# A change to a kernel

A Trainium2 kernel in Tile for eight cores. Each change is traced through the code before it is run; then its result is given, and at the end why.

## The inputs

From the reference program:

~~~python
D_MODEL = 1024
BATCH = 1
SEQ = 2048
DEPTH = 1
HEAD_DIM = 64
HEADS_PER_GROUP = 8
DILATION_GROUPS = ((128, 1), (512, 4), (2048, 16))
N_GROUPS = len(DILATION_GROUPS)
ATTN_QKV_WIDTH = N_GROUPS * HEADS_PER_GROUP * HEAD_DIM
ATTN_OUT_WIDTH = HEADS_PER_GROUP * HEAD_DIM
BAND_BLOCK = 128
ROPE_THETA = 10000.0
LRU_WIDTH = 1024
LRU_BLOCKS = 16
LRU_BLOCK_WIDTH = LRU_WIDTH // LRU_BLOCKS
CONV_WIDTH = 4
LRU_C = 8.0
N_BRANCHES = 2
SPLIT_SIZES = (ATTN_QKV_WIDTH, ATTN_QKV_WIDTH, ATTN_QKV_WIDTH, ATTN_OUT_WIDTH,
               LRU_WIDTH, LRU_WIDTH, N_BRANCHES * D_MODEL)
IN_WIDTH = sum(SPLIT_SIZES)
SPLIT_POINTS = [int(v) for v in np.cumsum(SPLIT_SIZES)[:-1]]
DEEPNORM_ALPHA = (2.0 * DEPTH) ** 0.25
DEEPNORM_BETA = (8.0 * DEPTH) ** -0.25
LN_EPS = 1e-5
NEG_INF = -1e30
kernel_name = "hybrid_dilated_attn_rglru_deepnorm"
~~~

The reference program's inputs, by name, type and shape, before any split over the cores:

~~~text
x: bfloat16 [1, 2048, 1024]
w_in: bfloat16 [1, 1024, 9216]
b_in: bfloat16 [1, 9216]
conv_w: bfloat16 [1, 4, 1024]
conv_b: bfloat16 [1, 1024]
lru_wr: bfloat16 [1, 16, 64, 64]
lru_br: bfloat16 [1, 1024]
lru_wi: bfloat16 [1, 16, 64, 64]
lru_bi: bfloat16 [1, 1024]
lru_lambda: bfloat16 [1, 1024]
w_attn_proj: bfloat16 [1, 512, 1024]
w_lru_proj: bfloat16 [1, 1024, 1024]
w_out: bfloat16 [1, 1024, 1024]
b_out: bfloat16 [1, 1024]
ln_gain: bfloat16 [1, 1024]
ln_bias: bfloat16 [1, 1024]
~~~

## The kernel

This version passes the check below.

~~~python
import numpy as np
import ml_dtypes
from concourse import mybir
import concourse.bass as bass
from concourse.kernels.custom_comms.mesh import tile_mesh_allgather_device, tile_mesh_alltoall_device
from concourse.libnrt import PhysicalAddress, get_dma_mask_from_physical, logical_to_physical_core_id
GRP = [list(range(8))]
BF = mybir.dt.bfloat16
F32 = mybir.dt.float32
A = mybir.AluOpType
AF = mybir.ActivationFunctionType
AX = mybir.AxisListType
S = 2048
HS = 1024
NB = ml_dtypes.bfloat16
ALPHA = 2.0 ** 0.25
MESH = ("core_a", "core_b", "hbm")
def input_shard_spec():
    return {
        "lru_wr": (None, MESH, None, None),
        "lru_wi": (None, MESH, None, None),
        "conv_w": (None, None, MESH),
        "conv_b": (None, MESH),
        "lru_br": (None, MESH),
        "lru_bi": (None, MESH),
        "lru_lambda": (None, MESH),
    }
def _tables():
    j = np.arange(32, dtype=np.float64)
    inv = (10000.0 ** (-(j.astype(np.float32)) / np.float32(32))).astype(np.float32)
    ang = np.arange(S, dtype=np.float32)[None, :] * inv[:, None]
    cos = np.cos(ang.astype(np.float64))
    sin = np.sin(ang.astype(np.float64))
    p = np.arange(128)
    cosT = cos[p % 32]
    sinT = sin[p % 32] * np.where((p % 64) < 32, -1.0, 1.0)[:, None]
    NEG = -1e30
    q = np.arange(128)[:, None]
    k = np.arange(128)[None, :]
    prev = np.where(q <= k, 0.0, NEG)
    diag = np.where(q >= k, 0.0, NEG)
    qi = (np.arange(128) % 64)[:, None]
    m2a = np.where(qi >= np.arange(64)[None, :], 0.0, NEG)
    m2b = np.where(qi + 64 >= k, 0.0, NEG)
    mask = np.concatenate([prev, diag, m2a, m2b], axis=1)
    ident = np.eye(128)
    return cosT.astype(NB), sinT.astype(NB), mask.astype(NB), ident.astype(NB)
class Weave:
    def __init__(self):
        self.i = 0
        self.side = []
    def add(self, gen, n, start, end):
        self.side.append([gen, n, 0, start, end])
    def drain(self, gen):
        for s in self.side:
            if s[0] is gen:
                for _ in gen:
                    pass
                s[2] = s[1]
    def tick(self):
        for s in list(self.side):
            gen, n, done, a, b = s
            want = n * min(1.0, max(0.0, (self.i - a) / (b - a)))
            while s[2] < want:
                try:
                    if next(gen) == "wait":
                        break
                    s[2] += 1
                except StopIteration:
                    s[2] = n + 10 ** 6
    def finish(self):
        for s in self.side:
            for _ in s[0]:
                pass
def kernel(tc, ins, outs):
    nc = tc.nc
    out = outs[0]
    cosT, sinT, maskT, identT = _tables()
    cos_d = nc.inline_tensor(cosT, name="cos_tab")
    sin_d = nc.inline_tensor(sinT, name="sin_tab")
    mask_d = nc.inline_tensor(maskT, name="mask_tab")
    id_d = nc.inline_tensor(identT, name="id_tab")
    pid = nc.sync.partition_id()
    pida = nc.scalar.partition_id()
    w_in = ins["w_in"][0]
    b_in = ins["b_in"][0]
    x = ins["x"][0]
    from contextlib import ExitStack
    with ExitStack() as st:
        P = st.enter_context(tc.sbuf_pool(name="per", bufs=1))
        W2 = st.enter_context(tc.sbuf_pool(name="w2", bufs=2))
        W3 = st.enter_context(tc.sbuf_pool(name="w3", bufs=3))
        PS = st.enter_context(tc.psum_pool(name="ps", bufs=2))
        DR = st.enter_context(tc.tile_pool(name="dr", bufs=1, space=bass.MemoryType.DRAM))
        BIG = st.enter_context(tc.sbuf_pool(name="big", bufs=10))
        st.enter_context(tc.manual_schedule(engines={mybir.EngineType.SP, mybir.EngineType.Pool}))
        dma = nc.sync.dma_start
        adma = nc.scalar.dma_start
        gdma = nc.gpsimd.dma_start
        xown = P.tile([128, 2, 1024], BF, name="xown")
        ident = P.tile([128, 128], BF, name="ident")
        Wm = P.tile([128, 8, 896], BF, name="Wm")
        brow = P.tile([29, 128], BF, name="brow")
        bnat = P.tile([128, 256], BF, name="bnat")
        mask = P.tile([128, 448], BF, name="mask")
        bd = P.tile([128, 2, 128], BF, name="bd")
        xo = P.tile([128, 2, 8, 128], BF, name="xo")
        wqk = w_in[:, 0:3072].rearrange("(k p) (t g c) -> p t g k c", p=128, t=2, g=3)
        wvv = w_in[:, 3072:5120].rearrange("(k p) (g c) -> p g k c", p=128, g=4)
        wug = w_in[:, 5120:7168].rearrange("(k p) (g c) -> p g k c", p=128, g=2)
        bqk = b_in[0:3072].rearrange("(t g c) -> t g c", t=2, g=3)
        def wload(eng, dst, n, src, after=None):
            w = src.shape[3]
            for g in range(n):
                d = eng(out=Wm[:, :, dst + g * w:dst + (g + 1) * w], in_=src[:, g])
                if after is not None:
                    tc.add_manual_dep(d.ins, after.ins.name,
                                      mybir.DependencyInfo(mybir.DependencyClass.Sync, mybir.DependencyReason.DATA),
                                      reason="gather first")
        dma(out=ident[:], in_=id_d[:])
        dma(out=xown[:, 0, :], in_=x[bass.ds(pid * 128, 128), :])
        wload(dma, 0, 2, wqk[:, 0, 0:2, :, bass.ds(pid * 64, 64)])
        wload(dma, 128, 2, wqk[:, 1, 0:2, :, bass.ds(pid * 64, 64)])
        adma(out=brow[0:2, :].rearrange("t (g c) -> t g c", g=2), in_=bqk[:, 0:2, bass.ds(pida * 64, 64)])
        for t in range(2):
            adma(out=brow[2:3, t * 64:(t + 1) * 64], in_=bqk[t:t + 1, 2, bass.ds(pida * 64, 64)])
        adma(out=brow[3:5, :], in_=b_in[5120:7168].rearrange("(g c) -> g c", g=2)[:, bass.ds(pida * 128, 128)])
        adma(out=brow[13:29, :], in_=b_in[7168:9216].rearrange("(t p) -> t p", p=128))
        adma(out=brow[9:13, :], in_=ins["conv_w"][0])
        for c, nm in ((5, "conv_b"), (6, "lru_br"), (7, "lru_bi"), (8, "lru_lambda")):
            adma(out=brow[c:c + 1, :], in_=ins[nm][:, :])
        adma(out=bnat[:].rearrange("p (g c) -> p g c", g=4),
             in_=b_in[3072:5120].rearrange("(g c) -> g c", g=4)[:, bass.ds(pida * 64, 64)].partition_broadcast(128))
        nc.vector.memset(bd[:], 0.0)
        for i, nm in enumerate(("lru_wr", "lru_wi")):
            for b in range(2):
                adma(out=bd[b * 64:(b + 1) * 64, i, b * 64:(b + 1) * 64], in_=ins[nm][0, b])
        hstate = P.tile([128, 1], F32, name="hstate")
        nc.vector.memset(hstate[:], 0.0)
        VN = P.tile([128, 16, 4, 65], BF, name="VN")
        nc.gpsimd.memset(VN[:, :, :, 64:65], 1.0)
        uraw = P.tile([128, 3 + S], BF, name="uraw")
        nc.gpsimd.memset(uraw[:, 0:3], 0.0)
        X = [[BIG.tile([128, 8, 4, 128], BF, name="big") for kh in range(2)] for h in range(2)]
        def own_transposed(h):
            pt = PS.tile([128, 1024], BF, name="tr")
            for k in range(8):
                nc.tensor.transpose(pt[:, k * 128:(k + 1) * 128], xown[:, h, k * 128:(k + 1) * 128], ident[:])
            nc.vector.tensor_copy(xo[:, h, 0:4, :].rearrange("p k t -> p (k t)"), pt[:, 0:512])
            last = nc.vector.tensor_copy(xo[:, h, 4:8, :].rearrange("p k t -> p (k t)"), pt[:, 512:1024])
            with tc.collective(replica_groups=GRP, shared_outs=[X[h][0][:], X[h][1][:]], sems=2, stream=f"x{h}") as cc:
                for kh in range(2):
                    inc = cc.remote_dma_broadcast_einops(
                        X[h][kh][:].rearrange("p r k t -> p r (k t)"),
                        xo[:, h, kh * 4:kh * 4 + 4, :].rearrange("p k t -> p (k t)"),
                        remote_sem=cc.sems[kh], repeat="R p f -> S p R f")
                for kh in range(2):
                    cc.wait_inc(cc.sems[kh], inc, acquire=[X[h][kh][:]])
            return last
        evac0 = own_transposed(0)
        cosb, sinb = [], []
        def load_tab(eng, h):
            cos = W2.tile([128, HS], BF, name="cos", bufs=1)
            sin = W2.tile([128, HS], BF, name="sin", bufs=1)
            eng(out=cos[:], in_=cos_d[:, h * HS:(h + 1) * HS])
            eng(out=sin[:], in_=sin_d[:, h * HS:(h + 1) * HS])
            cosb.append(cos)
            sinb.append(sin)
        wload(dma, 640, 1, wvv[:, 0:1, :, bass.ds(pid * 64, 64)], after=evac0)
        wload(dma, 704, 3, wvv[:, 1:4, :, bass.ds(pid * 64, 64)])
        load_tab(dma, 0)
        def load_mid():
            wload(dma, 384, 2, wug[:, :, :, bass.ds(pid * 128, 128)])
        def load_late():
            dma(out=xown[:, 1, :], in_=x[bass.ds(pid * 128 + HS, 128), :])
            dma(out=mask[:], in_=mask_d[:])
            wload(dma, 256, 2, wqk[:, :, 2, :, bass.ds(pid * 64, 64)])
        ptb = PS.tile([128, 1024], BF, name="tr")
        nc.tensor.transpose(ptb[:, 0:29], brow[:], ident[0:29, 0:29])
        bcol = P.tile([128, 29], F32, name="bcol")
        nc.vector.tensor_copy(bcol[:], ptb[:, 0:29])
        hb = P.tile([128, 29], F32, name="hb")
        nc.vector.tensor_scalar(out=hb[:], in0=bcol[:], scalar1=0.5, scalar2=None, op0=A.mult)
        sp = P.tile([128, 6], F32, name="sp")
        nc.scalar.activation(sp[:, 0:1], bcol[:, 8:9], AF.Abs)
        nc.scalar.activation(sp[:, 1:2], sp[:, 0:1], AF.Exp, scale=-1.0)
        nc.scalar.activation(sp[:, 2:3], sp[:, 1:2], AF.Ln, bias=1.0)
        nc.vector.tensor_scalar(out=sp[:, 3:4], in0=bcol[:, 8:9], scalar1=-1.0, scalar2=0.0, op0=A.mult, op1=A.max)
        nc.vector.tensor_tensor(out=sp[:, 3:4], in0=sp[:, 3:4], in1=sp[:, 2:3], op=A.add)
        nc.vector.tensor_scalar(out=sp[:, 4:5], in0=sp[:, 3:4], scalar1=4.0, scalar2=None, op0=A.mult)
        nc.vector.tensor_scalar(out=sp[:, 5:6], in0=sp[:, 3:4], scalar1=-4.0, scalar2=None, op0=A.mult)
        QT = P.tile([128, S], BF, name="QT")
        KT = P.tile([128, S], BF, name="KT")
        Q2 = P.tile([64, S], BF, name="Q2")
        K2 = P.tile([64, S], BF, name="K2")
        V1 = P.tile([128, 4, 4, 65], BF, name="V1")
        V2 = P.tile([128, 16, 65], BF, name="V2")
        scrV = DR.tile([2, S, 65], BF, name="scrV")
        gatD = [DR.tile([7, 128, 1024], BF, name=f"gat{h}") for h in range(2)]
        scrO1 = DR.tile([S, 34], F32, name="scrO1")
        scrO2 = DR.tile([S, 34], F32, name="scrO2")
        wg = [BIG.tile([128, 8, 512], BF, name="big") for c in range(4)]
        WV = Weave()
        bulk = []
        later = []
        ready = set()
        def tick():
            WV.i += 1
            if bulk and WV.i >= 7:
                o, i_ = bulk.pop(0)
                dma(out=o, in_=i_)
            for f in list(later):
                if f[0] <= WV.i:
                    later.remove(f)
                    f[1]()
            WV.tick()
        SG, GA = {}, {}
        def mm_T(ps, h, ti, c, ks):
            for k in ks:
                nc.tensor.matmul(ps[:].rearrange("p (r t) -> p r t", r=4), Wm[:, k, ti * 128:(ti + 1) * 128],
                                 X[h][k // 4][:, c * 4:c * 4 + 4, k % 4, :], start=(k == 0), stop=(k == 7))
        def new_mm():
            return PS.tile([128, 512], F32, name="mm", bufs=3)
        def rope_start(h, ti, raw):
            rot = W2.tile([128, HS], BF, name="rot")
            for b in range(2):
                dma(out=rot[b * 64:b * 64 + 32, :], in_=raw[b * 64 + 32:b * 64 + 64, :])
                dma(out=rot[b * 64 + 32:b * 64 + 64, :], in_=raw[b * 64:b * 64 + 32, :])
            def fin():
                t0 = h * HS
                cos, sin = cosb[h], sinb[h]
                t1 = W2.tile([128, HS], BF, name="t1", bufs=1)
                nc.vector.tensor_tensor(out=t1[:], in0=raw[:], in1=cos[:], op=A.mult)
                nc.vector.tensor_tensor(out=rot[:], in0=rot[:], in1=sin[:], op=A.mult)
                if ti < 2:
                    d = (QT, KT)[ti]
                    nc.vector.tensor_tensor(out=d[:, t0:t0 + HS], in0=t1[:], in1=rot[:], op=A.add)
                else:
                    nc.vector.tensor_tensor(out=Q2[:, t0:t0 + HS], in0=t1[0:64], in1=rot[0:64], op=A.add)
                    nc.vector.tensor_tensor(out=K2[:, t0:t0 + HS], in0=t1[64:128], in1=rot[64:128], op=A.add)
                if ti > 0:
                    ready.add(("qk" if ti == 1 else "q2", h))
            later.append((WV.i + 2, fin))
        def evac_raw(raw, ti, c, ps):
            nc.scalar.activation(raw[:, c * 512:(c + 1) * 512], ps[:], AF.Identity, bias=bcol[:, ti:ti + 1])
        def new_raw():
            return W2.tile([128, HS], BF, name="raw", bufs=2)
        def proj_qk(h, ti):
            raw = new_raw()
            for c in range(2):
                ps = new_mm()
                mm_T(ps, h, ti, c, range(8))
                evac_raw(raw, ti, c, ps)
                if c == 1:
                    rope_start(h, ti, raw)
                tick()
        def proj_first():
            raws = [new_raw(), new_raw()]
            pss = {}
            todo = [(0, 0), (0, 1), (1, 0)]
            for t in todo:
                pss[t] = new_mm()
                mm_T(pss[t], 0, t[0], t[1], range(4))
            for t in todo:
                mm_T(pss[t], 0, t[0], t[1], range(4, 8))
                evac_raw(raws[t[0]], t[0], t[1], pss[t])
                if t == (0, 1):
                    rope_start(0, 0, raws[0])
                    load_mid()
                tick()
            ps = new_mm()
            mm_T(ps, 0, 1, 1, range(8))
            evac_raw(raws[1], 1, 1, ps)
            rope_start(0, 1, raws[1])
            load_late()
            tick()
        def proj_u(h):
            t0 = h * HS
            for c in range(2):
                ps = new_mm()
                mm_T(ps, h, 3, c, range(8))
                nc.scalar.activation(uraw[:, 3 + t0 + c * 512:3 + t0 + (c + 1) * 512], ps[:], AF.Identity,
                                     bias=bcol[:, 3:4])
                tick()
        def proj_g(h):
            sg = W2.tile([128, HS], BF, name="sg")
            tg = W2.tile([128, HS], BF, name="tg", bufs=1)
            SG[h] = sg
            for c in range(2):
                sl = slice(c * 512, (c + 1) * 512)
                ps = new_mm()
                mm_T(ps, h, 4, c, range(8))
                nc.scalar.activation(sg[:, sl], ps[:], AF.Identity, bias=bcol[:, 4:5])
                nc.scalar.activation(tg[:, sl], ps[:], AF.Tanh, bias=hb[:, 4:5], scale=0.5)
                if c == 1:
                    def fin():
                        nc.vector.tensor_scalar(out=tg[:], in0=tg[:], scalar1=0.5, scalar2=0.5, op0=A.mult, op1=A.add)
                        nc.vector.tensor_tensor(out=sg[:], in0=sg[:], in1=tg[:], op=A.mult)
                        ready.add(("g", h))
                    later.append((WV.i + 2, fin))
                tick()
        def proj_v(h):
            t0 = h * HS
            bn = bnat[:].rearrange("p (g d) -> p g d", g=4)
            for t in range(8):
                ps = new_mm()
                for k in range(8):
                    nc.tensor.matmul(ps[:, 0:256], X[h][k // 4][:, t, k % 4, :], Wm[:, k, 640:896],
                                     start=(k == 0), stop=(k == 7))
                nc.vector.tensor_tensor(out=VN[:, h * 8 + t, :, 0:64], in0=ps[:, 0:256].rearrange("p (g d) -> p g d", g=4),
                                        in1=bn, op=A.add)
                if t % 2 == 1:
                    if t == 7:
                        for g in (1, 2):
                            gdma(out=scrV[g - 1, t0:t0 + HS, :].rearrange("(t p) f -> p t f", p=128),
                                 in_=VN[:, h * 8:h * 8 + 8, g, :])
                        for n in range(2 * h, 2 * h + 2):
                            gdma(out=V1[:, n, :, :], in_=scrV[0, n * 512:(n + 1) * 512, :].rearrange("(m r) f -> m r f", r=4))
                        gdma(out=V2[h * 64:(h + 1) * 64, :, :], in_=scrV[1, t0:t0 + HS, :].rearrange("(i r) f -> i r f", r=16))
                        ga = W2.tile([128, 8, 64], BF, name="ga")
                        GA[h] = ga
                        graw = VN[:, h * 8:h * 8 + 8, 3, 0:64]
                        nc.scalar.activation(ga[:], graw, AF.Tanh, scale=0.5)
                        def fin():
                            nc.vector.tensor_scalar(out=ga[:], in0=ga[:], scalar1=0.5, scalar2=0.5, op0=A.mult, op1=A.add)
                            nc.vector.tensor_tensor(out=ga[:], in0=ga[:], in1=graw, op=A.mult)
                            ready.add(("v", h))
                        later.append((WV.i + 2, fin))
                    tick()
        RL, RA = {}, {}
        def lru(h):
            while ("g", h) not in ready:
                yield "wait"
            snd = W2.tile([128, 8, 128], BF, name="sndl", bufs=1)
            sg = SG[h]
            ch = []
            a2s = W2.tile([128, 2, 512], F32, name="f1024", bufs=1)
            for c in range(2):
                t0 = h * HS + c * 512
                acc = W2.tile([128, 512], F32, name="a_", bufs=2)
                uc = W2.tile([128, 512], BF, name="uc")
                nc.vector.tensor_scalar(out=acc[:], in0=uraw[:, t0:t0 + 512], scalar1=bcol[:, 9:10], scalar2=bcol[:, 5:6],
                                        op0=A.mult, op1=A.add)
                for j in range(1, 4):
                    o = acc if j < 3 else uc
                    nc.vector.scalar_tensor_tensor(out=o[:], in0=uraw[:, t0 + j:t0 + j + 512], scalar=bcol[:, 9 + j:10 + j],
                                                   op0=A.mult, in1=acc[:], op1=A.add)
                yield
                tr = W2.tile([128, 512], F32, name="tr_", bufs=1)
                ti = W2.tile([128, 512], BF, name="ti_")
                for i, d in ((0, tr), (1, ti)):
                    ps = new_mm()
                    nc.tensor.matmul(ps[:], bd[:, i, :], uc[:], start=True, stop=True)
                    nc.scalar.activation(d[:], ps[:], AF.Tanh, bias=hb[:, 6 + i:7 + i], scale=0.5)
                a = acc
                a2 = a2s[:, c]
                nc.scalar.activation(a[:], tr[:], AF.Exp, bias=sp[:, 5:6], scale=sp[:, 5:6])
                nc.scalar.activation(tr[:], tr[:], AF.Tanh, bias=sp[:, 4:5], scale=sp[:, 4:5])
                nc.scalar.activation(a2, a[:], AF.Square)
                yield
                nc.vector.scalar_tensor_tensor(out=ti[:], in0=ti[:], scalar=1.0, op0=A.add, in1=uc[:], op1=A.mult)
                nc.vector.scalar_tensor_tensor(out=a2, in0=a2, scalar=1.0, op0=A.add, in1=tr[:], op1=A.mult)
                ch.append((a, a2, ti))
            yield
            mus = []
            for c in range(2):
                a, a2, ti = ch[c]
                mu = W2.tile([128, 512], BF, name="uc")
                nc.scalar.activation(mu[:], a2, AF.Sqrt, scale=0.25)
                mus.append(mu)
            yield
            for c in range(2):
                a, a2, ti = ch[c]
                nc.vector.tensor_tensor(out=ti[:], in0=mus[c][:], in1=ti[:], op=A.mult)
                hh = W2.tile([128, 512], BF, name="hh", bufs=1)
                nc.vector.tensor_tensor_scan(out=hh[:], data0=a[:], data1=ti[:], initial=hstate[:, 0:1], op0=A.mult, op1=A.add)
                nc.vector.tensor_copy(hstate[:], hh[:, 511:512])
                nc.vector.tensor_tensor(out=snd[:, c * 4:(c + 1) * 4, :].rearrange("p a b -> p (a b)"), in0=hh[:],
                                        in1=sg[:, c * 512:(c + 1) * 512], op=A.mult)
                yield
            rcv = W2.tile([128, 8, 128], BF, name="rcvl")
            tile_mesh_alltoall_device(tc, rcv[:], snd[:], replica_groups=GRP, stream=f"l{h}")
            RL[h] = rcv
        def attention(h):
            t0 = h * HS
            OC = W2.tile([128, 3, 8, 34], F32, name="OC", bufs=1)
            O12 = W2.tile([128, 2, 8, 34], F32, name="O12", bufs=1)
            QTr = QT[:].rearrange("p (m r) -> p r m", r=4)
            KTr = KT[:].rearrange("p (m r) -> p r m", r=4)
            Q2r = Q2[:].rearrange("p (m r) -> p r m", r=16)
            K2r = K2[:].rearrange("p (m r) -> p r m", r=16)
            class Unit:
                def __init__(u, blocks, dst, post=None):
                    u.blocks, u.dst, u.post = blocks, dst, post
                    u.off = [sum(b[0] for b in blocks[:i]) for i in range(len(blocks) + 1)]
                def s1(u):
                    sps = PS.tile([128, 512], F32, name="S", bufs=2)
                    sm = W3.tile([128, 512], F32, name="Sm", bufs=2)
                    u.pb = W3.tile([128, 512], BF, name="Pb", bufs=2)
                    for i, b in enumerate(u.blocks):
                        b[2](sps[:, u.off[i]:u.off[i + 1]])
                    for i, b in enumerate(u.blocks):
                        sl = slice(u.off[i], u.off[i + 1])
                        nc.vector.tensor_tensor_reduce(out=sm[:, sl], in0=sps[:, sl], in1=b[1], op0=A.add, op1=A.min,
                                                       scale=-0.125, scalar=1e30, accum_out=u.dst[:, i, 32:33])
                    for i, b in enumerate(u.blocks):
                        sl = slice(u.off[i], u.off[i + 1])
                        nc.scalar.activation(u.pb[:, sl], sm[:, sl], AF.Exp, bias=u.dst[:, i, 32:33], scale=-1.0)
                def s2(u):
                    n = u.off[-1]
                    kw = min(128, u.blocks[0][0])
                    pt = PS.tile([128, 1024], BF, name="tr")
                    for c in range(n // kw):
                        nc.tensor.transpose(pt[0:kw, c * 128:(c + 1) * 128], u.pb[:, c * kw:(c + 1) * kw], ident[:])
                    u.pts = W3.tile([128, 512], BF, name="pts", bufs=2)
                    n = n // kw * 128
                    nc.vector.tensor_copy(u.pts[0:kw, 0:n], pt[0:kw, 0:n])
                def s3(u):
                    nb = len(u.blocks)
                    ops = PS.tile([128, 512], F32, name="O", bufs=1)
                    kw = min(128, u.blocks[0][0])
                    for i, b in enumerate(u.blocks):
                        b[3](ops[:, i * 65:(i + 1) * 65],
                             [u.pts[0:kw, c * 128:(c + 1) * 128] for c in range(u.off[i] // kw, u.off[i + 1] // kw)])
                    o3 = ops[:, 0:nb * 65].rearrange("p (b f) -> p b f", f=65)
                    nc.scalar.copy(u.dst[:, :, 0:32].bitcast(BF), o3[:, :, 0:64])
                    nc.scalar.copy(u.dst[:, :, 33:34], o3[:, :, 64:65])
                    if u.post:
                        u.post()
            def blk01(g, n, r):
                k0 = 0 if n == 0 else n - 1
                def score(o):
                    if g == 0:
                        nc.tensor.matmul(o, QT[0:64, n * 128:(n + 1) * 128], KT[0:64, k0 * 128:(n + 1) * 128], start=True, stop=True)
                    else:
                        nc.tensor.matmul(o, QTr[64:128, r, n * 128:(n + 1) * 128], KTr[64:128, r, k0 * 128:(n + 1) * 128],
                                         start=True, stop=True)
                def pv(o, pts):
                    ks = [n] if n == 0 else [n - 1, n]
                    for i, kb in enumerate(ks):
                        v = VN[:, kb, 0, :] if g == 0 else V1[:, kb, r, :]
                        nc.tensor.matmul(o, pts[i], v, start=(i == 0), stop=(i == len(ks) - 1))
                return (128, mask[:, 128:256], score, pv) if n == 0 else (256, mask[:, 0:256], score, pv)
            def blk2(r8):
                w = 64 * (h + 1)
                def score(o):
                    for rr in range(2):
                        r = rr * 8 + r8
                        nc.tensor.matmul(o[rr * 64:(rr + 1) * 64], Q2r[:, r, h * 64:(h + 1) * 64], K2r[:, r, 0:w],
                                         start=True, stop=True)
                def pv(o, pts):
                    for rr in range(2):
                        r = rr * 8 + r8
                        nc.tensor.matmul(o[rr * 64:(rr + 1) * 64], pts[0][:, rr * 64:(rr + 1) * 64], V2[0:w, r, :],
                                         start=True, stop=True)
                return (w, mask[:, 256:320] if h == 0 else mask[:, 320:448], score, pv)
            units = []
            u0 = [Unit([blk01(0, 8 * h + 2 * j + e, 0) for e in range(2)], OC[:, 0, 2 * j:2 * j + 2, :]) for j in range(4)]
            def post1(n):
                gdma(out=scrO1[n * 512:(n + 1) * 512, :].rearrange("(m r) f -> m r f", r=4),
                     in_=O12[:, 0, (n - 2 * h) * 4:(n - 2 * h) * 4 + 4, :])
                if n % 2 == 1:
                    gdma(out=OC[:, 1, :, :], in_=scrO1[t0:t0 + HS, :].rearrange("(t p) f -> p t f", p=128))
            for n in (2 * h, 2 * h + 1):
                if n == 0:
                    units.append(Unit([blk01(1, 0, r) for r in range(4)], O12[:, 0, 0:4, :], lambda: post1(0)))
                else:
                    for rp in range(2):
                        j = (n - 2 * h) * 4 + rp * 2
                        units.append(Unit([blk01(1, n, rp * 2 + e) for e in range(2)], O12[:, 0, j:j + 2, :],
                                          (lambda n=n: post1(n)) if rp == 1 else None))
            def post2():
                d2 = scrO2[t0:t0 + HS, :].rearrange("(i rr r) f -> i rr r f", rr=2, r=8)
                for rr in range(2):
                    gdma(out=d2[:, rr, :, :], in_=O12[rr * 64:(rr + 1) * 64, 1, :, :])
                gdma(out=OC[:, 2, :, :], in_=scrO2[t0:t0 + HS, :].rearrange("(t p) f -> p t f", p=128))
            for q in range(2):
                units.append(Unit([blk2(q * 4 + b) for b in range(4)], O12[:, 1, q * 4:(q + 1) * 4, :],
                                  post2 if q == 1 else None))
            need = [("v", h)] * (len(units) - 2) + [("q2", h)] * 2
            need0 = [("qk", h)] * 4
            units, need = (u0 + units, need0 + need) if h == 0 else (units + u0, need + need0)
            N = len(units)
            for i in range(N + 2):
                while i < N and need[i] not in ready:
                    yield "wait"
                if i < N:
                    units[i].s1()
                if 1 <= i <= N:
                    units[i - 1].s2()
                if i >= 2:
                    units[i - 2].s3()
                yield
            yield
            yield
            nm, ll = OC[:, :, :, 32], OC[:, :, :, 33]
            M = W2.tile([128, 8], F32, name="cM", bufs=1)
            nc.vector.tensor_tensor(out=M[:], in0=nm[:, 0], in1=nm[:, 1], op=A.min)
            nc.vector.tensor_tensor(out=M[:], in0=M[:], in1=nm[:, 2], op=A.min)
            E = W2.tile([128, 3, 8], F32, name="cE", bufs=1)
            nc.vector.tensor_tensor(out=E[:], in0=M[:].unsqueeze(1).to_broadcast([128, 3, 8]), in1=nm, op=A.subtract)
            nc.scalar.activation(E[:], E[:], AF.Exp)
            yield
            L = W2.tile([128, 3, 8], F32, name="cL", bufs=1)
            nc.vector.tensor_tensor(out=L[:], in0=E[:], in1=ll, op=A.mult)
            nc.vector.tensor_tensor(out=M[:], in0=L[:, 0, :], in1=L[:, 1, :], op=A.add)
            nc.vector.tensor_tensor(out=M[:], in0=M[:], in1=L[:, 2, :], op=A.add)
            nc.vector.reciprocal(M[:], M[:])
            nc.vector.tensor_tensor(out=E[:], in0=E[:], in1=M[:].unsqueeze(1).to_broadcast([128, 3, 8]), op=A.mult)
            Y = W2.tile([128, 3, 8, 64], BF, name="cY", bufs=1)
            for g in range(3):
                nc.vector.tensor_tensor(out=Y[:, g], in0=OC[:, g, :, 0:32].bitcast(BF),
                                        in1=E[:, g, :].unsqueeze(2).to_broadcast([128, 8, 64]), op=A.mult)
            yield
            nc.vector.tensor_tensor(out=Y[:, 0], in0=Y[:, 0], in1=Y[:, 1], op=A.add)
            nc.vector.tensor_tensor(out=Y[:, 0], in0=Y[:, 0], in1=Y[:, 2], op=A.add)
            snd = W2.tile([128, 8, 64], BF, name="snda", bufs=1)
            nc.vector.tensor_tensor(out=snd[:], in0=Y[:, 0], in1=GA[h][:], op=A.mult)
            rcv = W2.tile([128, 8, 64], BF, name="rcva")
            tile_mesh_alltoall_device(tc, rcv[:], snd[:], replica_groups=GRP, stream=f"a{h}")
            RA[h] = rcv
            yield
        def gates():
            for dt in range(16):
                ps = new_mm()
                for k in range(8):
                    nc.tensor.matmul(ps[:, 0:256].rearrange("p (h t) -> p h t", h=2),
                                     wg[dt // 4][:, k, (dt % 4) * 128:(dt % 4 + 1) * 128], xo[:, :, k, :],
                                     start=(k == 0), stop=(k == 7))
                nc.scalar.activation(G[:, dt, :], ps[:, 0:256], AF.Tanh, bias=hb[:, 13 + dt:14 + dt], scale=0.5)
                if dt % 2 == 1:
                    tick()
        def gather_rows(yb, h):
            gat = gatD[h]
            with tc.collective(replica_groups=GRP, shared_outs=[gat[:]], sems=1, stream=f"rows{h}") as tcc:
                for arm in tc.SwitchCoreId([mybir.EngineType.Pool]):
                    lg = arm.logical % 128
                    rank = lg % 8
                    node = arm.logical // 128
                    root = logical_to_physical_core_id(lg - rank, node, trn_type="TRN2")
                    if rank == 0:
                        total = 0
                        for r in range(1, 8):
                            src = logical_to_physical_core_id(lg + r, node, trn_type="TRN2")
                            total += bin(get_dma_mask_from_physical(src, root)).count("1")
                        tcc.wait_entry_barrier(synchronizes=[gat[:]])
                        tcc.wait_inc(tcc.sems[0], total, acquire=[gat[:]])
                    else:
                        pa = PhysicalAddress.from_phys(root, node_id=node)
                        tcc.remote_dma(gat[rank - 1], yb[:], remote_sem=tcc.sems[0], pid=pa.pnc, routing_id=pa.rid,
                                       dma_engine_mask=get_dma_mask_from_physical(arm.pa.phys, root))
            with tc.If(pid == 0):
                dma(out=out[0, h * HS:h * HS + 128, :], in_=yb[:])
                dma(out=out[0, h * HS + 128:(h + 1) * HS, :].rearrange("(r p) f -> r p f", r=7), in_=gat[:])
        def phase2(h):
            rl = RL[h]
            xb = W2.tile([128, 1024], F32, name="f1024", bufs=1)
            nc.vector.scalar_tensor_tensor(out=xb[:], in0=xown[:, h, :], scalar=ALPHA, op0=A.mult, in1=bob[:], op1=A.add)
            mg = W2.tile([128, 8, 128], BF, name="raw", bufs=2)
            m1s = []
            for q in range(2):
                pl = new_mm()
                for j in range(4):
                    for k in range(8):
                        nc.tensor.matmul(pl[:, j * 128:(j + 1) * 128], wl[q][:, k, j * 128:(j + 1) * 128], rl[:, k, :],
                                         start=(k == 0), stop=(k == 7))
                m1 = W2.tile([128, 4, 128], BF, name="m1", bufs=2)
                nc.vector.scalar_tensor_tensor(out=m1[:], in0=G[:, 8 + q * 4:12 + q * 4, h * 128:(h + 1) * 128], scalar=1.0,
                                               op0=A.add, in1=pl[:].rearrange("p (a b) -> p a b", a=4), op1=A.mult)
                m1s.append(m1)
                tick()
            raf = RA[h][:].rearrange("p a b -> p (a b)")
            pt = PS.tile([128, 1024], BF, name="tr")
            for k in range(4):
                nc.tensor.transpose(pt[:, k * 128:(k + 1) * 128], raf[:, k * 128:(k + 1) * 128], ident[:])
            aT = W2.tile([128, 4, 128], BF, name="aT", bufs=1)
            nc.vector.tensor_copy(aT[:], pt[:, 0:512].rearrange("p (a b) -> p a b", a=4))
            for q in range(2):
                pa = new_mm()
                for j in range(4):
                    dt = q * 4 + j
                    for k in range(4):
                        nc.tensor.matmul(pa[:, j * 128:(j + 1) * 128], wa[:, k, dt * 128:(dt + 1) * 128], aT[:, k, :],
                                         start=(k == 0), stop=(k == 3))
                m2 = W2.tile([128, 4, 128], BF, name="m2", bufs=1)
                nc.vector.scalar_tensor_tensor(out=m2[:], in0=G[:, q * 4:q * 4 + 4, h * 128:(h + 1) * 128], scalar=1.0,
                                               op0=A.add, in1=pa[:].rearrange("p (a b) -> p a b", a=4), op1=A.mult)
                nc.vector.tensor_tensor(out=mg[:, q * 4:q * 4 + 4, :], in0=m1s[q][:], in1=m2[:], op=A.add)
            tick()
            z = xb
            stt = W2.tile([128, 2, 6], F32, name="stt", bufs=1)
            for c in range(2):
                sl = slice(c * 512, (c + 1) * 512)
                po = new_mm()
                for k in range(8):
                    nc.tensor.matmul(po[:], mg[:, k, :], wo[c][:, k, :], start=(k == 0), stop=(k == 7))
                nc.vector.scalar_tensor_tensor(out=z[:, sl], in0=po[:], scalar=0.5, op0=A.mult, in1=xb[:, sl], op1=A.add)
                nc.vector.bn_stats(stt[:, c, :], z[:, sl])
                tick()
            mv = W2.tile([128, 4], F32, name="mv", bufs=1)
            nc.vector.bn_aggr(mv[:, 0:2], stt[:])
            nc.vector.tensor_scalar(out=mv[:, 2:3], in0=mv[:, 1:2], scalar1=1e-5, scalar2=None, op0=A.add)
            nc.scalar.activation(mv[:, 2:3], mv[:, 2:3], AF.Sqrt)
            nc.vector.reciprocal(mv[:, 3:4], mv[:, 2:3])
            yb = W2.tile([128, 1024], BF, name="t1", bufs=1)
            nc.vector.tensor_scalar(out=yb[:], in0=z[:], scalar1=mv[:, 0:1], scalar2=mv[:, 3:4], op0=A.subtract, op1=A.mult)
            nc.vector.tensor_tensor(out=yb[:], in0=yb[:], in1=lng[:], op=A.mult)
            nc.vector.tensor_tensor(out=yb[:], in0=yb[:], in1=lnb[:], op=A.add)
            gather_rows(yb, h)
        att0, att1, lr0, lr1 = attention(0), attention(1), lru(0), lru(1)
        WV.add(att0, 18, 7, 22)
        WV.add(lr0, 9, 11, 21)
        proj_first()
        proj_v(0)
        own_transposed(1)
        def load_w(t, nm, q):
            if nm == "w_attn_proj":
                src = ins[nm][0].rearrange("(k p) c -> p k c", p=128)
            elif nm == "w_in":
                src = w_in[:, 7168 + q * 512:7168 + (q + 1) * 512].rearrange("(k p) c -> p k c", p=128)
            else:
                src = ins[nm][0][:, q * 512:(q + 1) * 512].rearrange("(k p) c -> p k c", p=128)
            n = src.shape[1] // 2
            for i in range(2):
                bulk.append((t[:, i * n:(i + 1) * n, :], src[:, i * n:(i + 1) * n, :]))
        def big():
            return BIG.tile([128, 8, 512], BF, name="big")
        wa = BIG.tile([128, 4, 1024], BF, name="big")
        wl = [big()]
        wo = []
        for q in range(4):
            load_w(wg[q], "w_in", q)
        load_w(wa, "w_attn_proj", 0)
        load_w(wl[0], "w_lru_proj", 0)
        proj_u(0)
        proj_g(0)
        proj_qk(0, 2)
        wl.append(big())
        load_w(wl[1], "w_lru_proj", 1)
        wo.append(big())
        load_w(wo[0], "w_out", 0)
        WV.add(att1, 19, 21, 36)
        WV.add(lr1, 9, 25, 36)
        proj_qk(1, 0)
        load_tab(dma, 1)
        proj_qk(1, 1)
        proj_v(1)
        proj_qk(1, 2)
        proj_u(1)
        proj_g(1)
        wo.append(big())
        load_w(wo[1], "w_out", 1)
        G = BIG.tile([128, 16, 256], BF, name="big")
        gates()
        lng = W2.tile([128, HS], BF, name="cos", bufs=1)
        lnb = W2.tile([128, HS], BF, name="sin", bufs=1)
        bob = W2.tile([128, HS], BF, name="tg", bufs=1)
        dma(out=lng[:], in_=ins["ln_gain"][0].partition_broadcast(128))
        dma(out=lnb[:], in_=ins["ln_bias"][0].partition_broadcast(128))
        dma(out=bob[:], in_=ins["b_out"][0].partition_broadcast(128))
        phase2(0)
        WV.drain(lr1)
        WV.drain(att1)
        phase2(1)
        WV.finish()
~~~

## The check

Each version is built for the chip and then run in the instruction-level simulator with its race detector on. The run must end, and the outputs must be finite and agree with the reference within bounds. A version can fail by a data race, a semaphore race, a deadlock, NaN or inf, wrong values, a read of memory that it has not written, or a refusal by the build. The simulator fills memory that was never written with NaN and refuses most reads of bytes that still belong to an earlier tile. Tile gives a tile its slot at its first write; tiles of one tag take their slots in the order in which the code first writes them, while other ready work may be reordered; a deadlock over slots is found when the kernel is built.

## Change 1, to the kernel above

~~~diff
--- before.py
+++ after.py
@@ -196,7 +196,6 @@
         V1 = P.tile([128, 4, 4, 65], BF, name="V1")
         V2 = P.tile([128, 16, 65], BF, name="V2")
         scrV = DR.tile([2, S, 65], BF, name="scrV")
-        gatD = [DR.tile([7, 128, 1024], BF, name=f"gat{h}") for h in range(2)]
         scrO1 = DR.tile([S, 34], F32, name="scrO1")
         scrO2 = DR.tile([S, 34], F32, name="scrO2")
         wg = [BIG.tile([128, 8, 512], BF, name="big") for c in range(4)]
@@ -362,16 +361,12 @@
                 nc.vector.scalar_tensor_tensor(out=a2, in0=a2, scalar=1.0, op0=A.add, in1=tr[:], op1=A.mult)
                 ch.append((a, a2, ti))
             yield
-            mus = []
-            for c in range(2):
-                a, a2, ti = ch[c]
-                mu = W2.tile([128, 512], BF, name="uc")
-                nc.scalar.activation(mu[:], a2, AF.Sqrt, scale=0.25)
-                mus.append(mu)
+            mu = W2.tile([128, 2, 512], BF, name="mu", bufs=1)
+            nc.scalar.activation(mu[:], a2s[:], AF.Sqrt, scale=0.25)
             yield
             for c in range(2):
                 a, a2, ti = ch[c]
-                nc.vector.tensor_tensor(out=ti[:], in0=mus[c][:], in1=ti[:], op=A.mult)
+                nc.vector.tensor_tensor(out=ti[:], in0=mu[:, c], in1=ti[:], op=A.mult)
                 hh = W2.tile([128, 512], BF, name="hh", bufs=1)
                 nc.vector.tensor_tensor_scan(out=hh[:], data0=a[:], data1=ti[:], initial=hstate[:, 0:1], op0=A.mult, op1=A.add)
                 nc.vector.tensor_copy(hstate[:], hh[:, 511:512])
@@ -531,8 +526,9 @@
                 if dt % 2 == 1:
                     tick()
         def gather_rows(yb, h):
-            gat = gatD[h]
-            with tc.collective(replica_groups=GRP, shared_outs=[gat[:]], sems=1, stream=f"rows{h}") as tcc:
+            gat = gats[h]
+            sl = [g[:, i, :] for g in gat for i in range(4)]
+            with tc.collective(replica_groups=GRP, shared_outs=[gat[0][:], gat[1][:]], sems=1, stream=f"rows{h}") as tcc:
                 for arm in tc.SwitchCoreId([mybir.EngineType.Pool]):
                     lg = arm.logical % 128
                     rank = lg % 8
@@ -543,15 +539,17 @@
                         for r in range(1, 8):
                             src = logical_to_physical_core_id(lg + r, node, trn_type="TRN2")
                             total += bin(get_dma_mask_from_physical(src, root)).count("1")
-                        tcc.wait_entry_barrier(synchronizes=[gat[:]])
-                        tcc.wait_inc(tcc.sems[0], total, acquire=[gat[:]])
+                        tcc.wait_entry_barrier(synchronizes=[gat[0][:], gat[1][:]])
+                        tcc.wait_inc(tcc.sems[0], total, acquire=[gat[0][:], gat[1][:]])
                     else:
                         pa = PhysicalAddress.from_phys(root, node_id=node)
-                        tcc.remote_dma(gat[rank - 1], yb[:], remote_sem=tcc.sems[0], pid=pa.pnc, routing_id=pa.rid,
+                        tcc.remote_dma(sl[rank], yb[:], remote_sem=tcc.sems[0], pid=pa.pnc, routing_id=pa.rid,
                                        dma_engine_mask=get_dma_mask_from_physical(arm.pa.phys, root))
+            o = out[0, h * HS:(h + 1) * HS, :].rearrange("(r p) f -> p r f", p=128)
             with tc.If(pid == 0):
-                dma(out=out[0, h * HS:h * HS + 128, :], in_=yb[:])
-                dma(out=out[0, h * HS + 128:(h + 1) * HS, :].rearrange("(r p) f -> r p f", r=7), in_=gat[:])
+                dma(out=o[:, 0, :], in_=yb[:])
+                dma(out=o[:, 1:4, :], in_=gat[0][:, 1:4, :])
+                dma(out=o[:, 4:8, :], in_=gat[1][:])
         def phase2(h):
             rl = RL[h]
             xb = W2.tile([128, 1024], F32, name="f1024", bufs=1)
@@ -641,10 +639,10 @@
         load_w(wo[0], "w_out", 0)
         WV.add(att1, 19, 21, 36)
         WV.add(lr1, 9, 25, 36)
+        proj_v(1)
+        load_tab(dma, 1)
         proj_qk(1, 0)
-        load_tab(dma, 1)
         proj_qk(1, 1)
-        proj_v(1)
         proj_qk(1, 2)
         proj_u(1)
         proj_g(1)
@@ -658,6 +656,7 @@
         dma(out=lng[:], in_=ins["ln_gain"][0].partition_broadcast(128))
         dma(out=lnb[:], in_=ins["ln_bias"][0].partition_broadcast(128))
         dma(out=bob[:], in_=ins["b_out"][0].partition_broadcast(128))
+        gats = [[BIG.tile([128, 4, 1024], BF, name="big") for i in range(2)] for h in range(2)]
         phase2(0)
         WV.drain(lr1)
         WV.drain(att1)
~~~

### Trace

1. Hunks in order.
 - The DRAM tiles `gatD` go.
 - In `lru`, two `uc`-tagged roots become one `mu` tile, `[128, 2, 512]` BF, `bufs=1`, made by one Sqrt over `a2s[:]`.
 - `gather_rows` lands peers' rows in SBUF tiles `gats[h]`, slices `sl[rank]`, and stores `out` with three DMAs.
 - For the second half, `proj_v(1)` and `load_tab(dma, 1)` move ahead of `proj_qk(1, 0)`.
 - Four more tiles of tag `big` are made before `phase2(0)`.

2. Is anything still named `gatD` or `mus`? `gather_rows` takes `gats[h]`, and the scan loop takes `mu[:, c]`, a `[128, 512]` operand. `gats` is bound before `phase2(0)` is called. Both names are settled.

3. Is `a2s` whole when the Sqrt reads it? The c loop writes `a2 = a2s[:, c]` for c = 0 and 1, with Square and then the scalar_tensor_tensor; both are emitted before the yield that precedes the Sqrt. The operands are SBUF, fp32 in and BF out on ScalarE, and legal. The second `lru` takes the sole `mu` slot after the first one's readers, which are all emitted in `lr0`. Nothing is missing here.

4. Does `mu` fit? It adds 2,048 bytes, so the sum is needed, rounding each tile to 32 bytes.
 - `P`: 4096+256+14336+256+512+896+512+4096+32+8320+4128+128+128+32+16384+2080+2080 = 58,272.
 - `BIG`: 10 × 8192 = 81,920.
 - `W2` before the change is 60,032, with `mu` 62,080.
 - `W3`: 4096+2048+2048 = 8,192.
 - Total 210,464. The Trainium skill's page on SBUF leaves about 208 KiB, 212,992 bytes. Some 2.5 KiB remain.

5. Can ten `big` slots carry eighteen tiles? X takes four, `wg` four, `wa` one and `wl[0]` one. `wl[1]` and `wo[0]` follow X[0], whose last readers are in `proj_qk(0, 2)`. `wo[1]` and `G` follow X[1], last read in `proj_g(1)`. After `gates()` the four `wg` tiles are dead; wa, wl×2, wo×2 and G are six, and four `gats` make ten. Each is 8 KiB. No cycle appears, because nothing that frees `wg` waits on `gats`.

6. Are the slices right? `sl` has eight entries; ranks 1 to 3 land in `gat[0][:, 1:4, :]` and ranks 4 to 7 in `gat[1][:]`. `o` is `[128, 8, 1024]`, with r selecting blocks of 128 rows. Index 0 of `gat[0]` is unwritten, but the store begins at 1. How a peer learns that rank 0's old `wg` bytes are free lies in the collective's entry barrier, whose code is not printed.

7. Now the reorder. What does attention for h = 1 wait for? `need = [("v", h)] * (len(units) - 2) + [("q2", h)] * 2`, and for h = 1 the list is `units + u0, need + need0`. Units for n = 2 and n = 3 come first, guarded by `("v", 1)` alone. Their score reads `QTr[64:128, r, n * 128:(n + 1) * 128]` and `KTr[64:128, r, k0 * 128:(n + 1) * 128]`. So the guard on V stood in for QT and KT also: with the old order, `ready` got "qk" before "v". That no longer holds, and the ticks decide.

8. Ticks before the second half: `proj_first` 4, `proj_v(0)` 4, `proj_u(0)` 2, `proj_g(0)` 2, `proj_qk(0, 2)` 2. `WV.i` is 14.
 - `proj_v(1)`: t = 1, 3, 5 bring 15, 16, 17. At t = 7 its `later.append((WV.i + 2, fin))` is due at 19. The tick brings 18.
 - `proj_qk(1, 0)`: c = 0 ticks to 19, and `fin` adds `("v", 1)`. At c = 1 `rope_start` sets QT's `fin` for 21; the tick brings 20.
 - `proj_qk(1, 1)`: c = 0 ticks to 21, and QT columns 1024 to 2047 are written. At c = 1 `rope_start` sets KT's `fin` for 23; the tick brings 22.

9. Does `att1` run at tick 22? `WV.add(att1, 19, 21, 36)`: at 21, want = 0. At 22, want = 19 × 1/15 = 1.27. `later` is served first, but KT's entry is due at 23, so it stays. Then `next(gen)` runs while `s[2]` is 0 and 1, which is two steps. In the first, `need[0]` is `("v", 1)`, in `ready` since 19, so no "wait" is yielded and `units[0].s1()` is emitted. The second emits `units[1].s1()` and `units[0].s2()`.

10. Which bytes do they read? For n = 2, k0 = 1, KTr m runs 128 to 383; token 4m + r gives 512 to 1535. The half 1024 to 1535 of KT is written only by `nc.vector.tensor_tensor(out=d[:, t0:t0 + HS], ...)` with t0 = 1024 in the `fin` of tick 23. The score matmul therefore comes before that write in program order. Tile's tracking makes the later write wait for this read, not the read wait for the write. The order is definite, so this is not a race.

11. Could an earlier write cover these columns? KT is `P.tile` with `bufs=1`, written at h = 0 in columns 0 to 1023 only. No memset touches it, and no earlier tile owned the bytes. The simulator has filled them with NaN. The slot already exists from the h = 0 write, so allocation raises nothing.

12. What follows from NaN there? The moving operand `KTr[...]` carries NaN in half its columns. The score bank `S` takes NaN in columns 128 to 255 of each block, `mask[:, 0:256]` is added, and `sm`, the Exp and the PV products are poisoned for tokens 1024 to 1535. It is the same on all cores and on every schedule, since the emission order is fixed by the Python ticks.

13. Do the other moves add anything? `load_tab(dma, 1)` still precedes the first `fin` that reads `cosb[1]`, due at tick 21. `proj_v(1)` needs X[1] from `own_transposed(1)`, emitted earlier. `("q2", 1)` still guards the last group's units.

14. Weighing: the sure fault is the read of KT's second half one tick before it is written. The gather's slot handover is only an unseen matter and comes later. As the unwritten bytes belong to no earlier tile and are NaN by the simulator's fill, the forecast is that NaN shows in the scores of `att1`; a report as an unwritten read is the near alternative.

Verdict before the run: it produces NaN or inf (chance of passing: 4 in 100).

### Result

The version read memory that it had not written, or went out of bounds.

~~~text
concourse.bass_interp.WorkerFailure: Worker process crashed during simulation: 1 (exit code 1), 2 (exit code 1), 3 (exit code 1), 4 (exit code 1), 5 (exit code 1), 6 (exit code 1), 7 (exit code 1), 8 (exit code 1)
Worker 1 raised RuntimeError: Attempt to read data for sbuf tensor KT_198 (id: 27) accessed memory that's partially uninitialized
(The other workers' errors are in this exception's `raised`, and on stderr.)
~~~

## Trying a fix

Steps 7 to 11 found it: the message's KT_198 is `KT`, whose columns 1024 to 1535 `units[0].s1()` reads at tick 22, before the `fin` of tick 23. Moving `proj_v(1)` first broke the implied order; every unit must also await `("qk", h)`, which keeps that move.

~~~diff
--- before.py
+++ after.py
@@ -478,5 +478,5 @@
             N = len(units)
             for i in range(N + 2):
-                while i < N and need[i] not in ready:
+                while i < N and not (need[i] in ready and ("qk", h) in ready):
                     yield "wait"
                 if i < N:
~~~

`att1` now yields "wait" at tick 22 and starts at 23, after KT's `fin`; QT's was emitted at 21. At h = 0 "qk" was already demanded by the first units. No tile or byte is added, and want lets `att1` catch up before tick 36. What remains is the hidden part: `gats` taking the `wg` slots, where a peer's write depends on the unprinted entry barrier. That is the main risk. Chance of passing: 80 in 100.

The patched version passed the check.

The pass confirms that the unwritten read is gone; the patched version was not run on a chip. The `gats` hunk was never tested alone. The patch cures the order and gives up only `att1`'s start at tick 22, now 23. "every unit must also await `("qk", h)`" is too wide: at h = 1 only the four group 1 units lacked a guard they needed. `need` itself is the other place to mend. Of KT's columns 1024 to 1535, `units[0].s1()` reads only those of r = 0 and 1; `units[1].s1()`, at the same tick, reads those of r = 2 and 3.

## Why change 1 failed

A readiness test must name every operand that the unit reads, unless the order of the producers or the tick at which the unit is released covers the rest. The rule comes from `attention`, where `need` holds one flag for each unit while a group 1 score also reads `QTr` and `KTr`.

In the passing kernel order covered this: `("qk", 1)` entered `ready` at 19 and `("v", 1)` at 23. A chip (not run) would be harmed, since the scores would use whatever bytes those columns hold, the write being placed after the read.

The trace in hindsight. The trace found the fault, but the forecast NaN did not come: the simulator refused the read first. Steps 7 to 10 decided it, and their ticks, the 1.27 and tokens 512 to 1535 recount correctly.

In step 12 the sentence that begins "The score bank `S` takes NaN" is false: the unwritten columns held the NaN fill, but the read of KT was refused, so no NaN reached the `S` bank. Step 14 repeats this in "NaN shows in the scores of `att1`"; its "near alternative", an unwritten read, is what happened.

Step 4's 210,464 bytes recounts. Step 6 left the slot handover to the unprinted collective code. The first result leaves that open; the patched version keeps those lines and passed, which speaks only for the simulator.

To carry over. When a change reorders the producers in a kernel that interleaves generators by readiness flags, list every tensor each guarded unit reads, and count the ticks at which each is written against the tick at which the unit is released. A flag for one operand may have covered another only through the old order.
